# Rescheduling the gate exponentials and one first-block GELU step within the scalar engine's expert sweep

A Trainium2 kernel in raw Bass, reviewed for correctness before it was run.

## The reference

~~~python
import math
import jax, jax.numpy as jnp
from jax import lax
import numpy as np
D_MODEL = 2048
BATCH = 1
SEQ = 512
DEPTH = 1
MIX_WIDTH = D_MODEL
ATTN_WIDTH = D_MODEL // 2
CONV_WIDTH = MIX_WIDTH - ATTN_WIDTH
DIFF_HEAD_DIM = 64
N_DIFF_HEADS = ATTN_WIDTH // (2 * DIFF_HEAD_DIM)
DIFF_V_DIM = 2 * DIFF_HEAD_DIM
Q_BLOCK = 128
CONV_K = 3
IN_COLS = 3 * ATTN_WIDTH + 3 * CONV_WIDTH
PEER_HEADS = 8
PEER_N_KEYS = 128
PEER_N_EXPERTS = PEER_N_KEYS * PEER_N_KEYS
PEER_QUERY_DIM = 256
PEER_HALF = PEER_QUERY_DIM // 2
PEER_TOPK = 16
TOKEN_BLOCK = 128
EPS = 1e-6
kernel_name = "hymba_diffattn_shortconv_peer"
def _rms(x, g):
    xf = x.astype(jnp.float32)
    y = xf * lax.rsqrt(jnp.mean(xf * xf, axis=-1, keepdims=True) + EPS)
    return (y * g.astype(jnp.float32)).astype(x.dtype)
def _alibi_slopes(n):
    return jnp.exp2(-8.0 * jnp.arange(1, n + 1, dtype=jnp.float32) / n)
def _diff_attention(q, k, v, lam):
    b, s, h, _, d = q.shape
    nb = s // Q_BLOCK
    scale = 1.0 / math.sqrt(d)
    slopes = _alibi_slopes(h)
    key_pos = jnp.arange(s, dtype=jnp.int32)
    q_blocks = jnp.moveaxis(q.reshape(b, nb, Q_BLOCK, h, 2, d), 1, 0)
    starts = jnp.arange(nb, dtype=jnp.int32) * Q_BLOCK
    def one_block(args):
        qb, start = args
        scores = jnp.einsum("bqhcd,bkhcd->bhcqk", qb, k).astype(jnp.float32) * scale
        q_pos = start + jnp.arange(Q_BLOCK, dtype=jnp.int32)
        dist = (q_pos[:, None] - key_pos[None, :]).astype(jnp.float32)
        scores = scores - slopes[:, None, None, None] * dist
        scores = jnp.where(dist >= 0, scores, -jnp.inf)
        p = jax.nn.softmax(scores, axis=-1)
        a = p[:, :, 0] - lam * p[:, :, 1]
        return jnp.einsum("bhqk,bkhe->bqhe", a.astype(v.dtype), v)
    out = lax.map(one_block, (q_blocks, starts))
    return jnp.moveaxis(out, 0, 1).reshape(b, s, h, v.shape[-1])
def _short_conv(bg, cg, xc, w):
    s = xc.shape[1]
    u = cg * xc
    up = jnp.pad(u, ((0, 0), (CONV_K - 1, 0), (0, 0)))
    y = up[:, 0:s] * w[0]
    for j in range(1, CONV_K):
        y = y + up[:, j:j + s] * w[j]
    return bg * y
def _peer(h, w_q, subkeys, u, v):
    b, s, dm = h.shape
    t = b * s
    ht = h.reshape(t, dm)
    q = (ht @ w_q).reshape(t, PEER_HEADS, 2, PEER_HALF)
    sc = jnp.einsum("thcd,hckd->thck", q, subkeys).astype(jnp.float32)
    s1, i1 = lax.top_k(sc[:, :, 0], PEER_TOPK)
    s2, i2 = lax.top_k(sc[:, :, 1], PEER_TOPK)
    cand = (s1[..., :, None] + s2[..., None, :]).reshape(t, PEER_HEADS, PEER_TOPK * PEER_TOPK)
    top, idx = lax.top_k(cand, PEER_TOPK)
    e1 = jnp.take_along_axis(i1, idx // PEER_TOPK, axis=-1)
    e2 = jnp.take_along_axis(i2, idx % PEER_TOPK, axis=-1)
    experts = (e1 * PEER_N_KEYS + e2).reshape(t, PEER_HEADS * PEER_TOPK)
    gates = jax.nn.softmax(top, axis=-1).reshape(t, PEER_HEADS * PEER_TOPK)
    nblk = t // TOKEN_BLOCK
    def one_block(args):
        hb, eb, gb = args
        ug = jnp.take(u, eb, axis=0)
        vg = jnp.take(v, eb, axis=0)
        act = jax.nn.gelu(jnp.einsum("tkd,td->tk", ug, hb), approximate=False) * gb.astype(hb.dtype)
        return jnp.einsum("tk,tkd->td", act, vg)
    out = lax.map(one_block, (ht.reshape(nblk, TOKEN_BLOCK, dm),
                              experts.reshape(nblk, TOKEN_BLOCK, -1),
                              gates.reshape(nblk, TOKEN_BLOCK, -1)))
    return out.reshape(b, s, dm)
def setup_inputs(seed: int = 0) -> dict:
    key = jax.random.key(seed)
    ks = jax.random.split(key, 17)
    def nrm(k, shape, scale):
        return jax.random.normal(k, shape, jnp.float32) * scale
    return {
        "x": nrm(ks[0], (BATCH, SEQ, D_MODEL), 1.0),
        "attn_norm_g": 1.0 + nrm(ks[1], (DEPTH, D_MODEL), 0.02),
        "w_in": nrm(ks[2], (DEPTH, D_MODEL, IN_COLS), D_MODEL ** -0.5),
        "q_norm_g": 1.0 + nrm(ks[3], (DEPTH, DIFF_HEAD_DIM), 0.02),
        "k_norm_g": 1.0 + nrm(ks[4], (DEPTH, DIFF_HEAD_DIM), 0.02),
        "lambda_q1": nrm(ks[5], (DEPTH, DIFF_HEAD_DIM), 0.1),
        "lambda_k1": nrm(ks[6], (DEPTH, DIFF_HEAD_DIM), 0.1),
        "lambda_q2": nrm(ks[7], (DEPTH, DIFF_HEAD_DIM), 0.1),
        "lambda_k2": nrm(ks[8], (DEPTH, DIFF_HEAD_DIM), 0.1),
        "subln_g": 1.0 + nrm(ks[9], (DEPTH, DIFF_V_DIM), 0.02),
        "conv_w": nrm(ks[10], (DEPTH, CONV_K, CONV_WIDTH), CONV_K ** -0.5),
        "w_out": nrm(ks[11], (DEPTH, MIX_WIDTH, D_MODEL), MIX_WIDTH ** -0.5),
        "ffn_norm_g": 1.0 + nrm(ks[12], (DEPTH, D_MODEL), 0.02),
        "peer_w_q": nrm(ks[13], (DEPTH, D_MODEL, PEER_HEADS * PEER_QUERY_DIM), D_MODEL ** -0.5),
        "peer_subkeys": nrm(ks[14], (DEPTH, PEER_HEADS, 2, PEER_N_KEYS, PEER_HALF), PEER_HALF ** -0.5),
        "peer_u": nrm(ks[15], (DEPTH, PEER_N_EXPERTS, D_MODEL), D_MODEL ** -0.5),
        "peer_v": nrm(ks[16], (DEPTH, PEER_N_EXPERTS, D_MODEL), 0.5),
    }
def reference(x, attn_norm_g, w_in, q_norm_g, k_norm_g, lambda_q1, lambda_k1, lambda_q2, lambda_k2,
              subln_g, conv_w, w_out, ffn_norm_g, peer_w_q, peer_subkeys, peer_u, peer_v):
    b, s, _ = x.shape
    splits = [ATTN_WIDTH, 2 * ATTN_WIDTH, 3 * ATTN_WIDTH,
              3 * ATTN_WIDTH + CONV_WIDTH, 3 * ATTN_WIDTH + 2 * CONV_WIDTH]
    for l in range(DEPTH):
        h = _rms(x, attn_norm_g[l])
        proj = h @ w_in[l]
        q, k, v, cb, cc, cx = jnp.split(proj, splits, axis=-1)
        q = _rms(q.reshape(b, s, N_DIFF_HEADS, 2, DIFF_HEAD_DIM), q_norm_g[l])
        k = _rms(k.reshape(b, s, N_DIFF_HEADS, 2, DIFF_HEAD_DIM), k_norm_g[l])
        v = v.reshape(b, s, N_DIFF_HEADS, DIFF_V_DIM)
        lam_init = 0.8 - 0.6 * math.exp(-0.3 * l)
        lam = (jnp.exp(jnp.sum(lambda_q1[l].astype(jnp.float32) * lambda_k1[l].astype(jnp.float32)))
               - jnp.exp(jnp.sum(lambda_q2[l].astype(jnp.float32) * lambda_k2[l].astype(jnp.float32)))
               + lam_init)
        a = _diff_attention(q, k, v, lam)
        a = (_rms(a, subln_g[l]) * (1.0 - lam_init)).reshape(b, s, ATTN_WIDTH)
        c = _short_conv(cb, cc, cx, conv_w[l])
        x = x + jnp.concatenate([a, c], axis=-1) @ w_out[l]
        x = x + _peer(_rms(x, ffn_norm_g[l]), peer_w_q[l], peer_subkeys[l], peer_u[l], peer_v[l])
    return x
_drawn_inputs = setup_inputs
def setup_inputs(seed=0):
    import zlib
    import numpy as np
    out = dict(_drawn_inputs(seed))
    spreads = {}
    factors = {'k_norm_g': 3.005, 'lambda_q1': 156.227, 'subln_g': 2.811, 'ffn_norm_g': 2.93}
    for name, (base, spread) in spreads.items():
        noise = np.random.default_rng([zlib.crc32(name.encode()), seed]).standard_normal(out[name].shape)
        drawn = base * np.exp(spread * noise) if base else spread * noise
        out[name] = __import__('jax').numpy.asarray(drawn.astype(out[name].dtype))
    for name, factor in factors.items():
        out[name] = (out[name] * factor).astype(out[name].dtype)
    return out
~~~

## The kernel before

This version passed the check below.

Parts that the change does not touch are left out, as marked.

~~~python
from contextlib import ExitStack
import math
import concourse.bass as bass
from concourse import mybir
F32 = mybir.dt.float32
F32R = mybir.dt.float32r
U32 = mybir.dt.uint32
ALU = mybir.AluOpType
ACT = mybir.ActivationFunctionType
AX = mybir.AxisListType
P = 128
SEQ = 512
D = 2048
KT = D // P
TB = SEQ // P
ATTN = D // 2
CONV = D - ATTN
HEADS = 8
HD = 64
VD = 2 * HD
CT = CONV // P
TAPS = 3
CHUNK = 512
PEER_HEADS = 8
N_KEYS = 128
N_EXPERTS = N_KEYS * N_KEYS
HALF = 128
TOPK = 16
SWEPT = SEQ - P
SWEPT_BLOCKS = TB - 1
TILES = N_EXPERTS // P
QUARTER = KT // 4
HALF_KT = KT // 2
PIECES = 6
PIECE_RING = 3
QKV_CHUNKS = 3 * ATTN // CHUNK
OUT_CHUNKS = D // CHUNK
MIX_ORDER = (0, 2, 1, 3)
RING = 8
DENSE = 2
GRID = DENSE * P
ROW = 2 * GRID
PAIRS = TILES // 2
GROUP = 4
GROUP_RING = 2
FIRST_ADDED = 7
LATE_AHEAD = RING // 2
QUAD = 32
QUADS = P // QUAD
NEAR, FAR = 0, 1
NEAR_QKV = 1 + 3 * (QKV_CHUNKS - 1)
NEAR_HEADS = NEAR_QKV + 2
EXTRA_AT = (6, 14)
EXTRA_TILES = [TOPK * j + b for b in EXTRA_AT for j in range(HEADS - 1)]
MOVED = [TILES - 4 + n - EXTRA_TILES[(n + 1) * (HEADS - 1) - 1] for n in range(len(EXTRA_AT))]
for n in range(len(EXTRA_AT)):
    EXTRA_TILES[(n + 1) * (HEADS - 1) - 1] += MOVED[n]
EXTRA = len(EXTRA_TILES)
KEPT_BY_POOL = 1 + 4 * (HEADS - 1)
NEAR_OUT = NEAR_HEADS + KEPT_BY_POOL
NEAR_TURNED = NEAR_OUT + 1 + 3 * (OUT_CHUNKS - 2)
FAR_QKV = 2 * (QKV_CHUNKS - 1)
FAR_TURNED = FAR_QKV + 2 * (OUT_CHUNKS - 1)
TURNED = NEAR_TURNED + FAR_TURNED
ODD_TURNED = TURNED - EXTRA
HALVES = 2
HEAD_MEANS = 2 * HEADS
LEFT, RIGHT, THIRD = 0, 1, 2
USES_A_HEAD = (3, 2, 3)
HALF_USES = tuple(n * (HEADS - 1) for n in USES_A_HEAD)
HALF_PLACES = ((THIRD, 0), (LEFT, 0), (RIGHT, 0), (THIRD, 1), (LEFT, 1), (THIRD, 2), (RIGHT, 1), (LEFT, 2))
TURNED_SINCE = (2, 1, 2, 2, 2, 1, 3, 2)
HALVES_A_HEAD = len(HALF_PLACES)
ZEROS_IN_HEADS = (1, 3, 5, 6, 7)
HALF_LOADS = (NEAR_QKV + 3, FAR_QKV + 1, 0)
HALF_STORES = (1, 1, 0)
NEAR_STORES = NEAR_TURNED - KEPT_BY_POOL
ZERO_DMAS = 2 * HEADS
EPS = 1e-6
LAM_INIT = 0.8 - 0.6 * math.exp(-0.3 * 0)
MASKED = -1.0e30
LOWEST = -3.0e38
V_Q, V_K, V_SUB, V_CONV = 0, 1, 2, 3
N_VEC = V_CONV + TAPS * CT
assert CT == HEADS and VD == P and HALF == P and N_KEYS == P
assert TILES == PEER_HEADS * TOPK
SPLIT_WQ = (1, 7)
QUERIES = (3, 9)
KEYS_TURNED = 7
QUERIES_OUT = (7, 13)
KEY_SCORES = (8, 14)
WQ_LOADS = (0, 6)
WQ_LOW = {2: (0, 0, 1), 3: (0, 1, 2), 4: (0, 2, 4), 8: (1, 0, 1), 9: (1, 1, 2), 10: (1, 2, 4)}
# ... lines 94 to 101 left out
SCATTERS_FROM = (3, TOPK + 2) + tuple(TOPK * h + 1 for h in range(2, PEER_HEADS))
SCATTER_TILES = (TOPK - 1,) * (PEER_HEADS - 1) + (11,)
DOTS_CAUGHT_UP, SUMS_CAUGHT_UP = 5, TOPK + 6
def one_or_two_behind(tile, caught_up):
    if tile < caught_up:
        return range(max(tile - 2, 0), max(tile - 1, 0))
    return range(tile - 1 - (tile == caught_up), tile)
def dots_of(tile):
    return one_or_two_behind(tile, DOTS_CAUGHT_UP)
def sums_of(tile):
# ... lines 112 to 129 left out
def decoder_layer(nc, x, attn_norm_g, w_in, q_norm_g, k_norm_g, lambda_q1, lambda_k1, lambda_q2, lambda_k2,
                  subln_g, conv_w, w_out, ffn_norm_g, peer_w_q, peer_subkeys, peer_u, peer_v, out):
    ctx = ExitStack()
    with ctx:
        def sb(name, shape, dt=F32):
            return ctx.enter_context(nc.sbuf_tensor(name, shape, dt))
        def sem(name):
            return ctx.enter_context(nc.semaphore(name))
# ... lines 138 to 146 left out
        KB = 1024
# ... lines 148 to 289 left out
        products_one = nc.dram_tensor("products_one", (N_EXPERTS * P, 1), F32, kind="Internal").ap()
        products_one_v = products_one.rearrange("(e t) o -> e (t o)", t=P)
        grid = nc.dram_tensor("grid", (N_EXPERTS * ROW, 1), F32, kind="Internal").ap()
        grid_v = grid.rearrange("(e t) o -> e (t o)", t=ROW)
        uT_all = nc.dram_tensor("uT_all", (TURNED * P, D), F32, kind="Internal").ap()
        mix_all = nc.dram_tensor("mix_all", (KT, P, SEQ), F32, kind="Internal").ap()
        x_mid = nc.dram_tensor("x_mid", (SWEPT_BLOCKS, P, D), F32, kind="Internal").ap()
        ps = ctx.enter_context(nc.psum_tensor("ps", [P, 8, CHUNK], F32))
# ... lines 298 to 432 left out
        def _(sp):
# ... lines 434 to 595 left out
            def load_group(i, group):
                rows = bass.ds(group * GROUP * P, GROUP * P)
                sp.dma_start(grid_rows[i][:, :, :].rearrange("p j t -> p (j t)"),
                             grid_v[rows, :].rearrange("(p j) t -> p (j t)", j=GROUP)).then_inc(group_in[i], 16)
            def sweep(i, choosing, last_head=False):
                for b in range(TOPK):
                    tile, last = TOPK * i + b, TOPK * i + b - 2
# ... lines 603 to 608 left out
                    sp.dma_start(u_tile[b % 2][:, :], source).then_inc(u_tile_in[b % 2], 16)
                    if choosing and b in WQ_LOADS:
                        load_wq(i + 2, WQ_LOADS.index(b))
                    if last_head and b == 5:
# ... lines 613 to 624 left out
            for i in range(PEER_HEADS - 2):
                sweep(i, choosing=True)
            sp.wait_ge(wq_used, 2 * PEER_HEADS)
            load_v(0)
            sweep(PEER_HEADS - 2, choosing=False)
            sweep(PEER_HEADS - 1, choosing=False, last_head=True)
            sp.wait_ge(key_scores_read, TB * PEER_HEADS)
            sp.wait_ge(grid_done, 16 * (ZERO_DMAS + PEER_HEADS * DENSE * TOPK))
# ... lines 633 to 828 left out
        def _(act):
# ... lines 830 to 858 left out
                        .then_inc(proj_kept[t], 1)
            def split_wc(j, p):
                act.wait_ge(wc_in[p % 2], 16 * (PIECES // 2 * j + p // 2 + 1))
                before_j, before = (j, p - PIECE_RING) if p >= PIECE_RING else (j - 1, p + PIECE_RING)
                if not (isinstance(before_j, int) and before_j < 0):
                    act.wait_ge(*((wc_half_used, PIECES // 2 * before_j + before // 2 + 1) if before % 2 == 0
                                  else (conv_done[before // 2], before_j + 1)))
                nc.scalar.activation(wc_hi[:, p % PIECE_RING, :, :], wc_raw[p % 2][:, :, :], ACT.Copy)\
                    .then_inc(wc_hi_ready, 1)
            chunks = QKV_CHUNKS
            square(0, 0)
            square(0, 1)
            high(0, 0)
            split_wi(0, 0)
            square(0, 2)
            high(0, 1)
            square(0, 3)
            split_wi(0, 1)
            high(0, 2)
            high(0, 3)
            act.wait_ge(lam_step, 1)
            nc.scalar.activation(lam[:, 2:4], lam[:, 0:2], ACT.Exp).then_inc(lam_step, 1)
            with act.Fori(0, chunks - 1) as c:
                split_wi(c, 2)
                split_wi(c, 3)
                split_wi(c + 1, 0)
                keep_qkv(c)
                split_wi(c + 1, 1)
            split_wi(chunks - 1, 2)
            split_wi(chunks - 1, 3)
            act.wait_ge(seg_stored[FAR], 16 * QUADS * FAR_QKV)
            for p in range(PIECE_RING - 1):
                split_wc(0, p)
            keep_qkv(chunks - 1)
            split_wc(0, PIECE_RING - 1)
            act.wait_ge(vec_turned, 2)
            def split_wo(c, q):
                split_weights(c, q, QKV_CHUNKS, out_done)
            def split_mix(q):
                act.wait_ge(mix_in[q], 16)
                if q == 0:
                    nc.scalar.activation(mix0_hi, mix0_raw, ACT.Copy).then_inc(mix_hi_ready, 1)
                    return
                nc.scalar.activation(mix_hi[:, QUARTER * q:QUARTER * (q + 1), :],
                                     mixT[:, QUARTER * q:QUARTER * (q + 1), :], ACT.Copy).then_inc(mix_hi_ready, 1)
            def mix_o(j):
                act.wait_ge(oT_ps, j + 1)
                nc.scalar.activation(o_mix, ps[:, 6, :], ACT.Copy, scale=vec[:, V_SUB:V_SUB + 1]).then_inc(o_out, 1)
            def head(j, first, last):
                def exps(qb):
                    act.wait_ge(max_ready, TB * j + qb + 1)
                    for c in range(2):
                        part = probs[:, qb % 2, c, 0:(qb + 1) * P]
                        nc.scalar.activation(part, part, ACT.Exp, bias=neg_max[:, qb % 2, c:c + 1],
                                             accum_out=row_sum[:, qb % 2, c:c + 1]).then_inc(exp_done, 1)
                def keep_aT(qb):
                    act.wait_ge(a_turned[qb % 2], 2 * j + qb // 2 + 1)
                    act.wait_ge(av_done[qb % 2], 2 * j + qb // 2)
                    nc.scalar.activation(aT[:, qb % 2, 0:(qb + 1) * P], ps[:, 6, 0:(qb + 1) * P], ACT.Copy)\
                        .then_inc(aT_ready, 1)
                split_wc(j, 3)
                if not first:
                    mix_o(j - 1)
                for i in range(2):
                    act.wait_ge(qkT_ps, 2 * j + i + 1)
                    nc.scalar.activation(qkT[:, i, :], ps[:, 6 + i, :], ACT.Copy,
                                         scale=vec[:, V_Q + i:V_Q + i + 1]).then_inc(qkT_ready, 1)
                exps(0)
                exps(1)
                split_wc(j, 4)
                keep_aT(0)
                exps(2)
                act.wait_ge(conv_done[1], j + 1)
                if not first:
                    act.wait_ge(conv_step, 2 * j - 1)
                nc.scalar.activation(c_sb, ps[:, 1, :], ACT.Copy).then_inc(cb_kept, 1)
                keep_aT(1)
                split_wc(j, 5)
                exps(3)
                if not last:
                    split_wc(j + 1, 0)
                else:
                    split_wo(0, 0)
                keep_aT(2)
                if not first:
                    act.wait_ge(conv_stored, 16 * j)
                act.wait_ge(conv_done[0], j + 1)
                nc.scalar.activation(b_sb, ps[:, 0, :], ACT.Copy).then_inc(cb_kept, 1)
                if not last:
                    split_wc(j + 1, 1)
                else:
                    split_mix(0)
                keep_aT(3)
                act.wait_ge(av_done[1], 2 * j + 2)
                if not first:
                    act.wait_ge(o_stored, 16 * j)
                nc.scalar.activation(o_sq, ps[:, 7, :], ACT.Square).then_inc(o_squared, 1)
                if not last:
                    split_wc(j + 1, 2)
                else:
                    split_wo(0, 1)
            head(0, first=True, last=False)
            with act.Fori(1, HEADS - 1) as j:
                head(j, first=False, last=False)
            head(HEADS - 1, first=False, last=True)
            chunks = OUT_CHUNKS
            mix_o(HEADS - 1)
            act.wait_ge(conv_done[2], CT)
            split_mix(2)
            act.wait_ge(mix_ready, 1)
            nc.scalar.activation(mix_hi[:, 0:QUARTER, :], mix0_hi.bitcast(F32), ACT.Copy).then_inc(mix0_kept, 1)
            nc.scalar.activation(mix_lo[:, 0:QUARTER, :], mix0_lo.bitcast(F32), ACT.Copy).then_inc(mix0_kept, 1)
            act.wait_ge(conv_step, 2 * CT)
            split_wo(0, 2)
            split_mix(1)
            split_mix(3)
            act.wait_ge(mix0_kept, 2)
            act.wait_ge(w_ready, 4 * QKV_CHUNKS + 2)
            act.wait_ge(w_used[0], QKV_CHUNKS + 1)
            for t in range(TB):
                act.dma_start(x_rows[:, t, :], x_v[t]).then_inc(x_in[t], 16)
            act.dma_start(gains[1], ffn_norm_g[0:1, :].to_broadcast([P, D])).then_inc(gain_in, 16)
            split_wo(0, 3)
            split_wo(1, 0)
            split_wo(1, 1)
            with act.Fori(1, chunks - 1) as c:
                split_wo(c, 2)
                split_wo(c, 3)
                split_wo(c + 1, 0)
                split_wo(c + 1, 1)
            split_wo(chunks - 1, 2)
            split_wo(chunks - 1, 3)
            def split_wq(h, c, early=False):
                act.wait_ge(wq_in[c], 16 * h + 16)
                if not early:
                    act.wait_ge(wq_used, 2 * h + c)
                elif (h, c) == (1, 1):
                    act.wait_ge(wq_used, 2)
                raw, part, _ = wq_early[h, c] if early else (w_peer, wq_hi, None)
                nc.scalar.activation(part[:, :, :], raw[:, :, :], ACT.Copy).then_inc(wq_hi_ready, 1)
            act.wait_ge(seg_stored[NEAR], 16 * QUADS * NEAR_STORES)
            split_wq(0, 0, early=True)
            for t in range(3):
                if t == 2:
                    act.wait_ge(seg_stored[FAR], 16 * QUADS * FAR_TURNED)
                square(1, t)
            high(1, 0)
            high(1, 1)
            square(1, 3)
            for t in range(2, TB):
                high(1, t)
            def queries_out(h, c):
                act.wait_ge(wq_used, 2 * h + c + 1)
                nc.scalar.activation(pqT[:, c, :], ps_early.get((h, c), ps_pq), ACT.Copy).then_inc(pqT_ready, 1)
                if c == 0:
                    act.wait_ge(keys_used, h + 1)
                    nc.scalar.activation(keysT[:, :, :], ps_keysT, ACT.Copy).then_inc(keysT_ready, 1)
            def key_scores_out(h, halves=range(2)):
                act.wait_ge(key_scores_read, TB * h)
                for c in halves:
                    act.wait_ge(key_scores_ps, 2 * h + c + 1)
                    nc.scalar.activation(key_scores[:, c, :, :], ps_key_scores[c], ACT.Copy)\
                        .then_inc(key_scores_ready, 1)
            def exp_gates(h, t):
                act.wait_ge(top_ready, TB * h + t + 1)
                nc.scalar.activation(gate_exps[:, t, :], top[:, t, :], ACT.Exp, bias=neg_top[:, t:t + 1],
                                     accum_out=gate_sum[:, t:t + 1]).then_inc(gates_exp, 1)
            act.wait_ge(h_ready, 2 * TB)
            split_wq(0, 1, early=True)
            queries_out(0, 0)
            split_wq(1, 0, early=True)
            key_scores_out(0, [0])
            queries_out(0, 1)
            split_wq(1, 1, early=True)
            key_scores_out(0, [1])
            exp_gates(0, 0)
            queries_out(1, 0)
            exp_gates(0, 1)
            def split_u(i, b, half):
                tile = TOPK * i + b
                if half == 0:
                    act.wait_ge(uT_half0_ps, tile + 1)
                if turned_before(tile):
                    if half == 0:
                        act.wait_ge(u_tile_in[tile % 2], 16 * (tile // 2 + 1))
                    nc.scalar.activation(uT_hi[half][:, :, :].rearrange("p k (a e) -> p k a e", a=QUADS),
                                         uT_rows[tile % 2][:, 8 * half:8 * half + 8, :, :], ACT.Copy).then_inc(uT_hi_ready[half], 1)
                    return
                if half == 1:
                    act.wait_ge(uT_half1_ps[b % 2], turned_by_pe(b % 2, tile + 1))
                nc.scalar.activation(uT_hi[half][:, :, :], ps_uT[half], ACT.Copy).then_inc(uT_hi_ready[half], 1)
            def gelu0(c):
                act.wait_ge(u_used[c % 2], c // 2 + 1)
                nc.scalar.activation(gelus0[:, c % TOPK:c % TOPK + 1], dots0[:, c % TOPK:c % TOPK + 1],
                                     ACT.Gelu).then_inc(gelu0_done, 1)
                if c % TOPK == 0:
                    act.wait_ge(gates_ready, 3 * (c // TOPK) + 1)
                act.wait_ge(gelu0_done, c + 1)
                nc.scalar.activation(acts0[:, c % TOPK:c % TOPK + 1], gelus0[:, c % TOPK:c % TOPK + 1], ACT.Copy,
                                     scale=gates[:, 0, c:c + 1]).then_inc(acts0_done, 1)
            def sweep(i, querying, choosing, last=False):
                for b in range(TOPK):
                    more = not (last and b == TOPK - 1)
                    if last and b == 1:
                        act.wait_ge(wq_used, 2 * PEER_HEADS)
                        split_v(0, 0, 0)
                    first = i == 0 and b == 0
                    if more:
                        split_u(i, b + 1, 0)
                    if i == 0 and b == 1:
                        exp_gates(0, 3)
                        key_scores_out(1)
                    if first:
                        act.wait_ge(swept[0], 1)
                        split_u(i, b + 1, 1)
                    act.wait_ge(swept[b % 2], TOPK // 2 * i + b // 2 + 1)
                    if i > 0 or b > 1:
                        act.wait_ge(swept_stored[b % 2], 32 * (TOPK // 2 * i + b // 2))
                    nc.scalar.activation(products[b % 2][:, :], ps[:, 4 + b % 2, 0:SWEPT], ACT.Gelu)\
                        .then_inc(swept_kept[b % 2], 1)
                    act.wait_ge(swept_kept[b % 2], TOPK // 2 * i + b // 2 + 1)
                    rows = bass.ds(i * TOPK * P + b * P, P)
                    act.dma_start(products_one_v[rows, :], products[b % 2][:, 0:P])\
                        .then_inc(swept_stored[b % 2], 16)
                    act.dma_start(grid_v[rows, 0:GRID], products[b % 2][:, P:SWEPT])\
                        .then_inc(swept_stored[b % 2], 16)
                    if last and b == TOPK - 2:
                        split_pair(0, 0)
                    if more and not first:
                        split_u(i, b + 1, 1)
                    for n in dots_of(TOPK * i + b):
                        gelu0(n)
                    if querying and b in SPLIT_WQ:
                        split_wq(i + 2, SPLIT_WQ.index(b))
                    if querying and b in QUERIES_OUT:
                        queries_out(i + 2, QUERIES_OUT.index(b))
                    if choosing and b % 4 == 3:
                        exp_gates(i + 1, b // 4)
                if querying:
                    key_scores_out(i + 2)
            def split_v(h, b, c):
                if isinstance(h, int) and h == 0 and b < 2:
                    act.wait_ge(v_one_in, 16 * (b + 1))
                elif b // 2 % 2 == 0:
                    act.wait_ge(v_two_in[0], 16 * (TOPK // GROUP * h + b // GROUP))
                else:
                    act.wait_ge(v_two_in[1], 16 * (TOPK // GROUP * h + b // GROUP + 1))
                nc.scalar.activation(v_hi[b % 2][:, :], v_raw(h, b), ACT.Copy).then_inc(v_hi_ready, 1)
            def split_pair(pair, i):
                act.wait_ge(weights_ready, pair + 1)
                nc.scalar.activation(a_hi[i % 2][:, :, :], products_of(i), ACT.Copy).then_inc(a_hi_ready, 1)
            split_u(0, 0, 0)
            queries_out(1, 1)
            split_u(0, 0, 1)
            exp_gates(0, 2)
            for i in range(PEER_HEADS - 2):
                sweep(i, querying=True, choosing=True)
            sweep(PEER_HEADS - 2, querying=False, choosing=True)
            sweep(PEER_HEADS - 1, querying=False, choosing=False, last=True)
            def dense(h, first, last):
                for b in range(TOPK):
                    pair = TOPK // 2 * h + b // 2
                    ahead = not (last and b >= TOPK - 2)
                    if not (first and b == 0):
                        if first and b == 1:
                            for n in range(2):
                                act.wait_ge(swept[n], TILES // 2)
                        if not (first and b < 2):
                            act.wait_ge(v_tile_used, TOPK * h + b - 1)
                        split_v(h, b, None)
                    if first and b == 2:
                        act.wait_ge(u_used[1], TILES // 2)
                        split_pair(1, 1)
                        gelu0(TILES - 1)
                    if ahead and b % 2 == 1 and not (first and b == 1):
                        split_pair(pair + 1, (b // 2 + 1) % 4)
            dense(0, first=True, last=False)
            with act.Fori(1, PEER_HEADS - 1) as h:
                dense(h, first=False, last=False)
            dense(PEER_HEADS - 1, first=False, last=True)
        @nc_block.vector
        def _(dve):
            v = nc.vector
            steps = Steps(dve, dve_step)
            link, done = steps.link, steps.done
            def past():
                dve.sem_inc(past_wait, 1)
            def mean(n, t):
                i = n * TB + t
                dve.wait_ge(ssq_ready, i + 1)
                v.tensor_scalar(rstd[:, i:i + 1], ssq[:, i:i + 1], 1.0 / D, EPS, ALU.mult, ALU.add)\
                    .then_inc(mean_ready, 1)
            def scale(n, t):
                i = n * TB + t
                dve.wait_ge(rstd_ready, n * HEAD_MEANS + i + 1)
                if t == 0:
                    dve.wait_ge(gain_in, 16 * (n + 1))
                v.scalar_tensor_tensor(out=h_rows[:, t, :], in0=x_rows[:, t, :], scalar=rstd[:, i:i + 1],
                                       in1=gains[n], op0=ALU.mult, op1=ALU.mult).then_inc(h_ready, 1)
            def low(n, t):
                i = n * TB + t
                dve.wait_ge(hT_ps, i + 1)
                for b in range(4):
                    bank = turned_bank(n, t, b).rearrange("p (k t) -> p k t", k=4)
                    part = slice(4 * b, 4 * b + 4), slice(t * P, (t + 1) * P)
                    target = hT_lo if n == 0 else h2T_lo
                    dve.wait_ge(hT_hi_ready, 4 * i + b + 1)
                    v.tensor_tensor(target[:, *part], bank, hT_hi[:, *part].bitcast(F32), ALU.subtract)\
                        .then_inc(hT_ready, 1)
            def split_weights(c, q, before, w_lo):
                dve.wait_ge(w_hi_ready, 4 * (c + before) + q + 1)
                v.tensor_tensor(w_lo[q % 2][:, :, :], w_raw[q % 2][:, :, :], w_hi[q % 2][:, :, :].bitcast(F32),
                                ALU.subtract).then_inc(w_ready, 1)
            def split_wi(c, q):
                split_weights(c, q, 0, wi_lo)
            def keep_qkv(c):
                for t in (1, 3):
                    dve.wait_ge(proj_done[t], c + 1)
                    v.tensor_copy(qkv[:, t, bass.ds(c * CHUNK, CHUNK)], ps[:, t, :]).then_inc(proj_kept[t], 1)
            def split_wc(j, p):
                dve.wait_ge(wc_hi_ready, PIECES * j + p + 1)
                v.tensor_tensor(wc_lo[:, p % PIECE_RING, :, :], wc_raw[p % 2][:, :, :],
                                wc_hi[:, p % PIECE_RING, :, :].bitcast(F32), ALU.subtract).then_inc(wc_ready, 1)
            chunks = QKV_CHUNKS
            mean(0, 0)
            scale(0, 0)
            mean(0, 1)
            scale(0, 1)
            low(0, 0)
            split_wi(0, 0)
            mean(0, 2)
            scale(0, 2)
            low(0, 1)
            mean(0, 3)
            split_wi(0, 1)
            scale(0, 3)
            low(0, 2)
            low(0, 3)
            def turn_rows(pair, n, stage, parts=range(4)):
                if parts[0] == 0:
                    if stage == "qkv":
                        loads, stores = n, n
                    elif pair == NEAR:
                        loads, stores = n - NEAR_OUT + HALF_LOADS[LEFT] + HALF_USES[LEFT], n - KEPT_BY_POOL
                    else:
                        loads, stores = n + 1 + HALF_USES[RIGHT], n
                    dve.wait_ge(seg_in[pair], 16 * loads + 16)
                    if isinstance(n, int) and n == 0:
                        pass
                    else:
                        dve.wait_ge(seg_stored[pair], 16 * QUADS * stores)
                for q in parts:
                    v.transpose(seg_turned[pair][:, :, 4 * q:4 * q + 4, :].rearrange("p r k e -> p k r e"),
                                seg_rows[pair][:, q * CHUNK:(q + 1) * CHUNK]
                                .rearrange("p (k r d) -> p k r d", r=QUADS, d=QUAD))\
                        .then_inc(seg_ready[pair], 1)
            def turn_half(x):
                for q in range(2):
                    v.transpose(half_turned[x][:, :, 4 * q:4 * q + 4, :].rearrange("p r k e -> p k r e"),
                                half_rows[x][:, q * CHUNK:(q + 1) * CHUNK]
                                .rearrange("p (k r d) -> p k r d", r=QUADS, d=QUAD))\
                        .then_inc(seg_ready[NEAR], 1)
            def turn_half_of_head(j, i):
                x, use = HALF_PLACES[i]
                use = USES_A_HEAD[x] * j + use
                dve.wait_ge(half_in[x], 16 * (HALF_LOADS[x] + use) + 16)
                dve.wait_ge(half_kept[x], 16 * QUADS * (HALF_STORES[x] + use))
                turn_half(x)
            turn_rows(NEAR, 0, "qkv")
            dve.wait_ge(vec_in, 16 * 10)
            for i in range(2):
                link(v.tensor_tensor(lam_prod[:, :], lam_in[:, 2 * i, :], lam_in[:, 2 * i + 1, :], ALU.mult))
                ins = v.reduce_sum(lam[:, i:i + 1], lam_prod[:, :], axis=AX.X)
                if i == 0:
                    link(ins)
                else:
                    ins.then_inc(lam_step, 1)
            dve.wait_ge(vec_turned, 1)
            link(v.tensor_copy(vec[:, :], ps[:, 4, 0:N_VEC]))
            link(v.tensor_scalar(vec[:, V_Q:V_Q + 1], vec[:, V_Q:V_Q + 1], HD ** -0.5, None, ALU.mult))
            v.tensor_scalar(vec[:, V_SUB:V_SUB + 1], vec[:, V_SUB:V_SUB + 1], 1.0 - LAM_INIT, None, ALU.mult)\
                .then_inc(vec_turned, 1)
            dve.wait_ge(lam_step, 2)
            link(v.tensor_tensor(neg_lam[:, :], lam[:, 3:4], lam[:, 2:3], ALU.subtract))
            link(v.tensor_scalar(neg_lam[:, :], neg_lam[:, :], -LAM_INIT, None, ALU.add))
            def qkv_chunk(c):
                split_wi(c, 2)
                turn_rows(NEAR, 3 * c + 1, "qkv")
                split_wi(c, 3)
                turn_rows(FAR, 2 * c, "qkv")
                turn_rows(NEAR, 3 * c + 2, "qkv")
                split_wi(c + 1, 0)
                keep_qkv(c)
                turn_rows(FAR, 2 * c + 1, "qkv")
                split_wi(c + 1, 1)
                turn_rows(NEAR, 3 * c + 3, "qkv")
            qkv_chunk(0)
            with dve.Fori(1, chunks - 1) as c:
                qkv_chunk(c)
            split_wi(chunks - 1, 2)
            turn_rows(NEAR, NEAR_QKV, "qkv")
            split_wi(chunks - 1, 3)
            turn_rows(NEAR, NEAR_QKV + 1, "qkv")
            dve.wait_ge(w_used[2], chunks)
            split_wc(0, 0)
            split_wc(0, 1)
            keep_qkv(chunks - 1)
            def split_wo(c, q):
                if not (isinstance(c, int) and c == 0 and q < 2):
                    split_weights(c, q, QKV_CHUNKS, wo_lo)
                    return
                high, low_part = ((wo0_hi, wo0_lo), (w_hi[1], wo_lo[1]))[q]
                dve.wait_ge(w_hi_ready, 4 * QKV_CHUNKS + q + 1)
                v.tensor_tensor(low_part[:, :, :], wo_raw0, high[:, :, :].bitcast(F32), ALU.subtract).then_inc(w_ready, 1)
            def split_mix(q):
                dve.wait_ge(mix_hi_ready, MIX_ORDER.index(q) + 1)
                if q == 0:
                    v.tensor_tensor(mix0_lo, mix0_raw, mix0_hi.bitcast(F32), ALU.subtract).then_inc(mix_ready, 1)
                    return
                part = slice(QUARTER * q, QUARTER * (q + 1))
                v.tensor_tensor(mix_lo[:, part, :], mixT[:, part, :], mix_hi[:, part, :].bitcast(F32), ALU.subtract)\
                    .then_inc(mix_ready, 1)
            def norm_qk(j, part):
                rows = [qkv[:, :, bass.ds(i * ATTN + j * P, P)] for i in range(2)]
                if part == 1:
                    dve.wait_ge(rstd_ready, TB + 2 * j + 1)
                    if not (isinstance(j, int) and j == 0):
                        dve.wait_ge(qkT_ps, 2 * j)
                    for i in range(2):
                        v.tensor_tensor(qk_n[:, i, :].rearrange("p (t c d) -> p t c d", t=TB, c=2),
                                        rows[i].rearrange("p t (c d) -> p t c d", c=2),
                                        qk_ss[:, 8 * i:8 * i + 8].rearrange("p (t c) -> p t c", c=2).unsqueeze(3)
                                        .to_broadcast([P, TB, 2, HD]), ALU.mult).then_inc(qk_normed, 1)
                    return
                done(v.tensor_tensor(sq[:, 0, :].rearrange("p (t n) -> p t n", t=TB), rows[0], rows[0], ALU.mult))
                link(v.tensor_tensor(sq[:, 1, :].rearrange("p (t n) -> p t n", t=TB), rows[1], rows[1], ALU.mult))
                link(v.reduce_sum(qk_ss[:, :], sq[:, :, :].rearrange("p a (g d) -> p (a g) d", d=HD), axis=AX.X))
                v.tensor_scalar(qk_ss[:, :], qk_ss[:, :], 1.0 / HD, EPS, ALU.mult, ALU.add).then_inc(mean_ready, 1)
# ... lines 1297 to 1560 left out
            def add(c):
# ... lines 1562 to 1568 left out
                dve.wait_ge(v0_used[c % 2], c // 2 + 1)
            def sweep(i, querying, choosing, last=False):
                for b in range(TOPK):
                    c = TOPK * i + b
                    split_first = choosing and turned_before(c + 1) and (b % 4 == 2 or i == PEER_HEADS - 2)
                    if c == 1:
                        split_u(2, 1)
                    if split_first:
                        split_u(c + 1, 0)
                    if choosing:
                        choose(i + 1, b, 0)
                    if last and b == TOPK - 1:
# ... lines 1581 to 1583 left out
                    if last and b == TOPK - 2:
                        weigh_pair(0)
                    second_first = choosing and b == 2
                    if second_first:
                        choose(i + 1, b, 1)
                        split_u(c + 1, 1)
                    for n in dots_of(c):
                        dot(n)
                    if choosing and not second_first:
                        choose(i + 1, b, 1)
                    if querying and b in WQ_LOW:
# ... lines 1595 to 1632 left out
            for i in range(PEER_HEADS - 2):
                sweep(i, querying=True, choosing=True)
            sweep(PEER_HEADS - 2, querying=False, choosing=True)
            sweep(PEER_HEADS - 1, querying=False, choosing=False, last=True)
            def weigh(h):
                dve.wait_ge(cells_in, 16 * TOPK * (h + 1))
# ... lines 1639 to 1995 left out
_INS = ["x", "attn_norm_g", "w_in", "q_norm_g", "k_norm_g", "lambda_q1", "lambda_k1", "lambda_q2", "lambda_k2",
        "subln_g", "conv_w", "w_out", "ffn_norm_g", "peer_w_q", "peer_subkeys", "peer_u", "peer_v"]
def kernel(**inputs):
# ... lines 1999 to 2003 left out
    for name in _INS:
        a = _np.ascontiguousarray(inputs[name])
        arrays[f"in_{name}"] = a
        args.append(nc.dram_tensor(f"in_{name}", a.shape, mybir.dt.from_np(a.dtype), kind="ExternalInput").ap())
    args.append(nc.dram_tensor("out", (1, SEQ, D), F32, kind="ExternalOutput").ap())
# ... lines 2009 to 2011 left out
~~~

## The change

During the expert sweep, the scalar engine stalled at the end of some tiles, waiting for the vector engine's top-k result or dot product while split and GELU work for the next tile was ready. The change moves each `exp_gates` call from the end of every fourth tile to the following tile, just after the first half of the next expert tile has been split. Block 3 of each head therefore moves to the first tile of the next sweep. In the sweep of head 6, the first-block GELU that closes tile 2 is likewise moved to tile 3, behind the first half-split of tile 4, because the vector engine produces that dot late.

~~~diff
--- before.py
+++ after.py
@@ -1055,8 +1055,10 @@
                     act.wait_ge(gates_ready, 3 * (c // TOPK) + 1)
                 act.wait_ge(gelu0_done, c + 1)
                 nc.scalar.activation(acts0[:, c % TOPK:c % TOPK + 1], gelus0[:, c % TOPK:c % TOPK + 1], ACT.Copy,
                                      scale=gates[:, 0, c:c + 1]).then_inc(acts0_done, 1)
+            def gelus_last(i, b):
+                return i == PEER_HEADS - 2 and b == 2
             def sweep(i, querying, choosing, last=False):
                 for b in range(TOPK):
                     more = not (last and b == TOPK - 1)
                     if last and b == 1:
@@ -1064,8 +1066,14 @@
                         split_v(0, 0, 0)
                     first = i == 0 and b == 0
                     if more:
                         split_u(i, b + 1, 0)
+                    if gelus_last(i, b - 1):
+                        gelu0(TOPK * i + b - 1)
+                    if i > 0 and b == 0:
+                        exp_gates(i, TB - 1)
+                    if choosing and b % 4 == 0 and b > 0:
+                        exp_gates(i + 1, b // 4 - 1)
                     if i == 0 and b == 1:
                         exp_gates(0, 3)
                         key_scores_out(1)
                     if first:
@@ -1085,16 +1093,15 @@
                     if last and b == TOPK - 2:
                         split_pair(0, 0)
                     if more and not first:
                         split_u(i, b + 1, 1)
-                    for n in dots_of(TOPK * i + b):
-                        gelu0(n)
+                    if not gelus_last(i, b):
+                        for n in dots_of(TOPK * i + b):
+                            gelu0(n)
                     if querying and b in SPLIT_WQ:
                         split_wq(i + 2, SPLIT_WQ.index(b))
                     if querying and b in QUERIES_OUT:
                         queries_out(i + 2, QUERIES_OUT.index(b))
-                    if choosing and b % 4 == 3:
-                        exp_gates(i + 1, b // 4)
                 if querying:
                     key_scores_out(i + 2)
             def split_v(h, b, c):
                 if isinstance(h, int) and h == 0 and b < 2:
~~~

## The check

The check is the build for the chip, then a run in the instruction-level simulator with its race detector on. The run must end, and the outputs must be finite and agree with the reference within bounds. The ways it can end:

A. it passes
B. a data race: two accesses to the same memory (SBUF, PSUM or DRAM) that nothing orders, a PSUM bank conflict among them
C. a semaphore race: a wait that different increments can meet, or an increment or clear that is not ordered with a wait and can change what the wait sees
D. deadlock or hang: instructions wait on each other for ever, whether the build finds the cycle, the simulator stops, or the run times out
E. NaN or inf turns up in an output or on the way
F. wrong values: finite, but they differ from the reference by more than the check allows
G. a read of memory that was never written or still holds another tile's data, or an access out of bounds
H. the build refuses the kernel: no space, an operand or instruction that the hardware rules do not allow, or a check of the builder such as low-precision accumulation
I. the chip stops the program with an error

## The review, before the run

**Gate exponentials, counts.** Previously the call was `exp_gates(i + 1, b // 4)` at b = 3, 7, 11, 15. Now blocks 0, 1, 2 are issued at b = 4, 8, 12, and block 3 by `if i > 0 and b == 0: exp_gates(i, TB - 1)`. Sweeps 0 to 6 have `choosing` set, so heads 1 to 7 get blocks 0 to 2. Sweeps 1 to 7 supply block 3 for the same heads. Head 0 keeps its explicit calls. There are 32 calls in the same order, so the `top_ready` thresholds `TB * h + t + 1` and the `gates_exp` total are unchanged.

**Gate exponentials, order.** The call for (i, 3) now runs at b = 0. `gelu0(16 * i)`, which waits for `gates_ready`, runs at b = 1, so that chain closes. Each exponential moves later, so overwriting `gate_exps` is no riskier than before.

The calls now stand behind `split_u(i, b + 1, 0)`. That waits for the PE's turn of the next tile or its load, and by the visible order the vector split it rests on belongs to the previous step. Block 3 also follows `key_scores_out(i + 2)`, whose `key_scores_read` count comes from choosing head i+1. The vector engine's own wait for `gates_exp` is not shown, so a small doubt remains.

**Moved GELU: the place that deserves the least trust.** `gelus_last(i, b)` is true only for i = 6, b = 2, which is tile 98. The skipped loop is `for n in dots_of(TOPK * i + b)`. For tiles above 5, `one_or_two_behind` returns `range(tile - 1, tile)`, so `dots_of(98)` is {97}. The call left out is `gelu0(97)`.

The replacement runs at b = 3, where `gelus_last(i, b - 1)` holds. It calls `gelu0(TOPK * i + b - 1)`, which is `gelu0(96 + 3 - 1)` = `gelu0(98)`. The argument is the tile of the skipped step, not the tile whose dot that step consumes; it should have been 97. At the end of b = 3, `dots_of(99)` = {98} calls `gelu0(98)` again. Tile 97 is never done and tile 98 is listed twice.

**Semaphore count inside `gelu0(98)`.**
- `dots_of` covers 0, 1, 2, then 3 and 4 together at tile 5, then one index per tile. At the end of tile 97 the engine has issued `gelu0(0)` to `gelu0(96)`, so `gelu0_done` stands at 97.
- `act.wait_ge(u_used[c % 2], c // 2 + 1)` asks for `u_used[0] >= 50`. The vector engine's `dot(98)` in its step 99 should supply this. Its split of tile 100 half 0 needs the scalar split just issued, so this wait can be met.
- The GELU activation raises `gelu0_done` to 98.
- `act.wait_ge(gelu0_done, c + 1)` then asks for 99.

The only visible increment of `gelu0_done` is the activation inside `gelu0`, on this same engine. The next one lies behind the wait. The Trainium skill, "TensorE: Matmul & The Clock Gate", describes the scalar queue as strict FIFO, so nothing later can pass. The scalar engine stops in sweep 6 at b = 3.

The PE soon runs out of split tiles. The other engines then wait behind it.

**Could something else show first?** The wrong column (tile 98 in place of 97) would give wrong values, but the run stops before any output is complete. `dots0` column 2 is read only after `u_used`, so no uninitialised read or race precedes the stop. No operand, shape, dtype or allocation changes, so the build's operand rules are unaffected. `sweep(PEER_HEADS - 2, ...)` is called with a Python integer, so the special case really is emitted.

Chances: A 2%, B 1%, C 1%, D 93%, E 0.5%, F 1.5%, G 0.5%, H 0.3%, I 0.2%.

Forecast: D

## The result

The version deadlocked.

~~~text
DeadlockException: Deadlock detected!
simulate(): machine quiescent with 7 timeline(s) still parked — deadlock:
  core 0 I-11596: parked on SemWait { wait: SyncWait { sync_type: semaphore, id: 228, ant_name: Some("acts0_done"), wait_mode: sem_ge_imm, wait_value: Some(98), wait_reg: None }, receive_overhead_ns: 11 }
  core 0 I-1289: parked on SemWait { wait: SyncWait { sync_type: semaphore, id: 212, ant_name: Some("uT_ready1"), wait_mode: sem_ge_imm, wait_value: Some(102), wait_reg: None }, receive_overhead_ns: 0 }
  core 0 I-21812: parked on SemWait { wait: SyncWait { sync_type: semaphore, id: 211, ant_name: Some("uT_ready0"), wait_mode: sem_ge_imm, wait_value: Some(101), wait_reg: None }, receive_overhead_ns: 12 }
  core 0 I-3583: parked on SemWait { wait: SyncWait { sync_type: semaphore, id: 226, ant_name: Some("v0_used1"), wait_mode: sem_ge_imm, wait_value: Some(49), wait_reg: None }, receive_overhead_ns: 8 }
  core 0 I-7079: parked on SemWait { wait: SyncWait { sync_type: semaphore, id: 221, ant_name: Some("u_used0"), wait_mode: sem_ge_imm, wait_value: Some(50), wait_reg: None }, receive_overhead_ns: 8 }
  core 0 I-7081: parked on DeviceAcquire { device: Engine { engine: Activation, component: WAIT_STAGE }, role: OTHER, parts: DeviceParts { mask: 65535, mode: 0 } }
  core 0 I-7083: parked on DeviceAcquire { device: Engine { engine: Activation, component: WAIT_STAGE }, role: OTHER, parts: DeviceParts { mask: 65535, mode: 0 } }
  Core 0: DVE waits for ACT, ACT waits for DVE.
  The program has branches, so an instruction said to be still to come may never run.
  Core 0: DVE is stuck at I-11596 (EventSemaphore, just before kernel.py:1573): acts0_done (Sem228) is 97 and must be >= 98. ACT I-7081 (Activation, kernel.py:1057) would add 1, but comes 1 instruction after I-7079, where ACT is stuck; 30 more instructions would add to it.
  Core 0: ACT is stuck at I-7079 (Activation, kernel.py:1052): u_used0 (Sem221) is 49 and must be >= 50. DVE I-25226 (ISA, kernel.py:1565) would add 1, but comes 9 instructions after I-11596, where DVE is stuck; 14 more instructions would add to it.
  Core 0: SP is stuck at I-1289 (DMACopy, kernel.py:609): uT_ready1 (Sem212) is 100 and must be >= 102. DVE I-11617 (TensorTensor, kernel.py:1542) would add 1, but comes 13 instructions after I-11596, where DVE is stuck; 27 more instructions would add to it.
[cut]
~~~

## The repair

A later version passed the same check. Against the failing version:

~~~diff
--- before.py
+++ after.py
@@ -1062,19 +1062,20 @@
                 for b in range(TOPK):
                     more = not (last and b == TOPK - 1)
                     if last and b == 1:
                         act.wait_ge(wq_used, 2 * PEER_HEADS)
                         split_v(0, 0, 0)
                     first = i == 0 and b == 0
                     if more:
                         split_u(i, b + 1, 0)
                     if gelus_last(i, b - 1):
-                        gelu0(TOPK * i + b - 1)
+                        for n in dots_of(TOPK * i + b - 1):
+                            gelu0(n)
                     if i > 0 and b == 0:
                         exp_gates(i, TB - 1)
                     if choosing and b % 4 == 0 and b > 0:
                         exp_gates(i + 1, b // 4 - 1)
                     if i == 0 and b == 1:
                         exp_gates(0, 3)
                         key_scores_out(1)
                     if first:
                         act.wait_ge(swept[0], 1)
~~~

## Why

**The fault.** The change leaves out the GELU loop at tile 98, since `gelus_last(i, b)` holds only for i = 6, b = 2. It then puts this back at b = 3:

`gelu0(TOPK * i + b - 1)`

With i = 6 and b = 3 the argument is 96 + 3 - 1 = 98, the number of the skipped step. The skipped loop was over `dots_of(98)`. `one_or_two_behind` returns `range(tile - 1, tile)` above its caught-up tile, so that loop held only 97. `gelu0(97)` is therefore never issued.

**The counts.** `dots_of` gives 0, 1, 2 at tiles 2 to 4, then 3 and 4 at tile 5, then one index per tile. After tile 97 the scalar engine has issued `gelu0(0)` to `gelu0(96)`, which is 97 calls. The tool agrees: `acts0_done (Sem228) is 97`.

**The order on each engine.**
- ACT reaches I-7079 at `kernel.py:1052`, inside `gelu0`. It needs `u_used0` at 50, and `c // 2 + 1` is 50 for the even tile c = 98. The increment of `acts0_done`, I-7081, comes one instruction later.
- DVE reaches I-11596, a wait for `acts0_done` at 98. Line 1573 falls among the lines left out just after `def add(c):`. The threshold is the one that completing `gelu0(97)` would meet. The next `u_used0` increment, I-25226, comes nine instructions later.

`u_used0` stands at 49, which matches one increment for each even tile from 0 to 96. The fiftieth belongs to tile 98, whose dot the vector engine takes in step 99.

So DVE waits for an `acts0_done` increment that lies behind ACT's wait. ACT waits for a `u_used0` increment that lies behind DVE's wait. This matches `DVE waits for ACT, ACT waits for DVE.` SP's wait on `uT_ready1` follows from it, since the DVE instruction that would add to that semaphore also comes after I-11596.

**A second stop behind the first.** Even with `u_used0` at 50, `gelu0(98)` would raise `gelu0_done` only to 98 and then wait for `c + 1` = 99. By the printed code that wait could not be met either. The run never got there, so this is not run.

**The repair.** It replaces the call by `for n in dots_of(TOPK * i + b - 1):` and `gelu0(n)`. At i = 6, b = 3 this issues `gelu0(97)`. That call waits on `u_used[1]` at 49 rather than on tile 98's dot, and it takes `gelu0_done` and `acts0_done` to 98. DVE's wait is then met, and `gelu0(98)` follows once, at the end of b = 3. This cures the fault, because every index is again issued once and in order.

The repair touches no other line. The moved `exp_gates` calls and the deferral through `gelus_last` are in the passing version unchanged, so neither caused the stop.

**Not settled.** The bodies of `add` and `dot` are left out, so their part is inferred from line numbers and counts. The report is cut, and it names no engine for I-21812 or I-3583.

## On a chip

The chip would very probably hang as well, since this is a real cycle of semaphore waits between two in-order engines and not an objection of the checker alone. This rests on the tool's report and on the Trainium skill's "Debugging Trainium Hangs", which lists an unsatisfiable set of semaphore waits among the causes of kernel hangs. No chip run is shown.

## The review in hindsight

The review was right on the letter and on the line. What decided it was evaluating `dots_of(98)` to {97} and the new argument to 98, then counting 97 GELU calls against the thresholds in `gelu0`.

It has a real flaw, in the mechanism. It says of the `u_used[0] >= 50` wait that "this wait can be met", and places the stop at the next one, `gelu0_done` at 99. The run stopped ACT at the `u_used0` wait itself.

The review checked only DVE's split of tile 100 on the way to `dot(98)`. It did not ask who consumes `acts0_done`, which the missing `gelu0(97)` should have raised. The consuming wait is in lines left out, so its exact place could not be read. The printed increment `.then_inc(acts0_done, 1)` still showed that the 98th increment of that count now stood behind the wait for tile 98's dot. That was reason to leave the `u_used[0]` wait open.

For the same reason the other engines do not simply "wait behind" ACT: DVE is one half of the cycle.

## What to carry to other kernels

When a step of a software-pipelined loop is moved to a later trip, write out the indices that the old place consumed and those that the new place issues. A step number and the index it handles may differ by the pipeline's lag, as 98 and 97 did here. The increments that a skipped index would have made are then missing or come late, from another index's call, so look for waits on those semaphores on other engines as well as on the same one. Calling the original index function with the old step's number at the new place, as the repair does, keeps the two in step.
